# A change to a kernel

A Trainium2 kernel in raw Bass. Each change is traced through the code before it is run; then its result is given, and at the end why.

## The inputs

From the reference program:

~~~python
D_MODEL = 1024
BATCH = 1
SEQ = 512
DEPTH = 2
CHUNK = 64
Q_BLOCK = 128
D_MIX = D_MODEL
N_GROUPS = 4
GROUP_WIDTH = D_MIX // N_GROUPS
HEAD_DIM = 64
GROUP_HEADS = GROUP_WIDTH // HEAD_DIM
MLA_Q_LORA = D_MODEL // 4
MLA_KV_LORA = D_MODEL // 8
MLA_NOPE = HEAD_DIM
MLA_ROPE = HEAD_DIM // 2
MLA_V = HEAD_DIM
ROPE_BASE = 10000.0
DIFF_QK = HEAD_DIM // 2
IDX_HEADS = 8
IDX_DIM = 32
TOPK_MAX = 256
CONV_WIDTH = 3
NUM_BUCKETS = 32
MAX_DISTANCE = 128
N_BIAS_HEADS = 2 * GROUP_HEADS + GROUP_HEADS
NORM_EPS = 1e-6
NEG = -1e30
IN_COLS = sum(w for _, w in IN_SPLITS)
DEPTH_2 = 1
MIX_WIDTH = D_MODEL
N_HEADS = MIX_WIDTH // HEAD_DIM
N_HEADS_B = N_HEADS // 4
N_HEADS_A = N_HEADS - N_HEADS_B
WIDTH_A = N_HEADS_A * HEAD_DIM
WIDTH_B = N_HEADS_B * HEAD_DIM
DILATED_PATTERNS = ((128, 1), (512, 4), (2048, 16))
DIL_BLOCK = 128
MOBA_BLOCK = 256
MOBA_TOPK = 3
MOBA_QCHUNK = 64
N_MEM = 256
CROSS_HEADS = 4
CROSS_HEAD_DIM = D_MODEL // CROSS_HEADS
REL_BUCKETS = 32
def setup_inputs(seed=0):
    out = dict(first_inputs(seed))
    for name, value in second_inputs(seed + 1).items():
        if name != "x":
            out[name + "_2"] = value
    return out
def setup_inputs(seed=0):
    import zlib
    import numpy as np
    out = dict(_drawn_inputs(seed))
    spreads = {}
    factors = {'mla_qa_g': 8.0,
     'mla_kva_g': 7.48,
     'g_out_b_2': 3.321,
     'g_cross_2': 8.0,
     'g_mem_2': 8.0,
     'g_ffn2_2': 3.751}
    for name, (base, spread) in spreads.items():
        noise = np.random.default_rng([zlib.crc32(name.encode()), seed]).standard_normal(out[name].shape)
        drawn = base * np.exp(spread * noise) if base else spread * noise
        out[name] = __import__('jax').numpy.asarray(drawn.astype(out[name].dtype))
    for name, factor in factors.items():
        out[name] = (out[name] * factor).astype(out[name].dtype)
    return out
~~~

## The kernel

This version passes the check below. Parts that the changes do not touch are left out, as marked.

~~~python
from contextlib import ExitStack
import numpy as np
import concourse.bass as bass
from concourse import mybir
P = 128
S = 512
D = 1024
KC = D // P
NT = S // P
NQB = S // P
DEPTH = 2
CHUNK = 64
# ... lines 13 to 17 left out
EPS = 1e-6
NEG = 1e30
TAKEN = -3e38
RING = 4
SLOT = 8 * P
LAYER_SLOTS = 44
# ... lines 24 to 34 left out
F32 = mybir.dt.float32
F32R = mybir.dt.float32r
# ... lines 37 to 43 stand in the diff
          "DB0", "DB1", "DC0", "DC1", "DH0", "DH1") + tuple(f"OUT{c}" for c in range(KC))
TAKE = ("QI0", "QI1", "KR", "KI", "CQ0", "CQ1", "CKV", "BQ0", "BK0", "VT0", "BQ1", "BK1", "VT1", "UK", "UV", "UQ",
        "GT0", "GT1", "GT2", "GT3", "DB0", "VT2", "DB1", "VT3", "SQ0", "SK0", "SQ1", "SK1", "DC0", "DC1",
        "GT4", "GT5", "DH0", "DH1", "GT6", "GT7") + tuple(f"OUT{c}" for c in range(KC))
FILLERS = ("BQ1", "VN0", "BK1", "VT1", "UK0", "UQ0", "UK1", "UQ1", "UQ2", "UV0", "UQ3", "UV1", "GT0", "VN1", "GT1", "GT2", "GT3",
           "DB0", "VT2", "DB1", "VN2", "VT3", "SQ0", "SK0", "VN3", "SQ1", "SK1", "SS0", "DC0", "SR0", "DC1", "SR1",
           "GT4", "GT5", "DH0", "DH1", "GT6", "GT7")
JOBS = ("QI0", "QI1", "KR", "CQ0", "CQ1", "CKV", "BQ0", "BK0", "VT0") + tuple(n for n in FILLERS if n[:2] not in ("VN", "UK", "UV")) \
# ... lines 52 to 55 left out
IDX_JOBS = ("CQ1", "CKV", "BQ0", "BK0")
# ... lines 57 to 65 left out
MIX_WINDOWS = (
    ("Q1", "K1", "VT1"),
    ("Q2", "K2", "VT2"),
    ("Q3", "K3", "VT3", "KV0", "KV1"),
    ("Q4", "K4", "VT4", "KV2", "KV3"),
# ... lines 71 to 73 left out
    ("KV8", "KV9", "KV10", "KV11", "KV12", "KV13"))
MIX_REST, MIX_LAST = "KV14", "KV15"
# ... lines 76 to 82 stand in the diff
    + [MIX_REST, MIX_LAST] + [f"{w}{c}" for w in ("OUT", "CQ", "CO") for c in range(KC)]
V_FIRST = [f"KV{n}" for n in range(KC, 2 * KC, 2)]
THIRD = ("MT1", "MT2", "MSUM")
MIX_JOBS = [name for name in MIX_ORDER if name[:2] != "VN" and name not in V_FIRST and name not in THIRD]
MIX_JOB = {name: FFN1_JOB + FFN_JOBS + n for n, name in enumerate(MIX_JOBS)}
# ... lines 88 to 129 left out
FFN2_JOB = FFN1_JOB + FFN_JOBS + len(MIX_JOBS)
FINAL_JOB = FFN2_JOB + FFN_JOBS
# ... lines 132 to 138 stand in the diff
LOW_LAG = 4
STEPS, B_STEPS, C_STEP = 32, 16, 24
# ... lines 141 to 232 left out
CQ_ENDED = [[int(name[2]) for name, k in fills if name[:2] == "CQ" and k == KC - 1] for fills in CROSS_PLAN]
# ... lines 234 to 239 stand in the diff
    return 4 * (n // (4 * (NQB - 1))) + n % 4, n % (NQB - 1) + 1
# ... lines 241 to 247 left out
def rounded(ap):
    return ap.bitcast(F32R)
def build(nc, x, wstream, params, gains, tab1, tab2, hot1, hot2, rope, ident_in, mem, lines1, lines2, out):
    ctx = ExitStack()
    with ctx:
        place = {}
        def sb(name, shape):
            t = ctx.enter_context(nc.sbuf_tensor(name, shape, F32))
            place[name] = nc.sbuf_base - 4 * int(np.prod(shape[1:]))
            assert int(np.prod(shape[1:])) < S // 2 or place[name] % 128 == 0
            return t
        def over(name, of, shape, word=0):
            return nc.alloc_sbuf_tensor_at(name, shape, F32, offset=place[of] + 4 * word)
        def sem(name):
            return ctx.enter_context(nc.semaphore(name))
# ... lines 263 to 266 left out
        turned = [bank("turned0"), bank("turned1")]
        opsum = [bank("o0"), bank("o1")]
        ring = sb("ring", [P, RING, SLOT])
        wlo = over("wlo", "ring", [P, RING, SLOT])
        whi = sb("whi", [P, 2, SLOT])
        xT = sb("xT", [P, KC, S])
        hhi = sb("hhi", [P, KC, S])
        hlo = sb("hlo", [P, KC, S])
        yT = sb("yT", [P, KC, S])
# ... lines 276 to 287 stand in the diff
        halves = sb("halves", [P, 2])
        par = sb("par", [P, N_PAR])
        gain = sb("gain", [P, N_GAIN])
        gain2 = sb("gain2", [P, KC])
        gnext, last = sb("gnext", [P, KC]), sb("last", [P, 1])
        mhalf = sb("mhalf", [P, 16])
        ms = sb("ms", [P, 16])
        negmax = sb("negmax", [P, 4])
# ... lines 296 to 325 left out
        index = view(NQB - 1, S)
# ... lines 327 to 349 left out
        memsq = memN
# ... lines 351 to 361 left out
        inner_lo = over("inner_lo", "arena", [P, FC, S], inner_at + FC * S)
# ... lines 363 to 368 left out
        xsq_ready, xsq2_ready, xt_done, xt_out, xt_out2 = sem("xsq_ready"), sem("xsq2_ready"), sem("xt_done"), sem("xt_out"), sem("xt_out2")
# ... lines 370 to 383 stand in the diff
        hh_ready, h_ready = sem("hh_ready"), sem("h_ready")
# ... lines 385 to 390 left out
        topk_step = sem("topk_step")
# ... lines 392 to 398 stand in the diff
        beps_ready = sem("beps_ready")
# ... lines 400 to 402 left out
        v_turned, v_copied = sem("v_turned"), sem("v_copied")
        idx_bank = (score[0], score[1], opsum[0], opsum[1])
        V_BANK = (opsum[1], opsum[1], opsum[0], opsum[1])
        x_bank = (proj[0], proj[1], turned[0], turned[1], score[0], score[1], opsum[0], opsum[1])
# ... lines 407 to 415 left out
        ffn_step, inner_done, inner_split = sem("ffn_step"), sem("inner_done"), sem("inner_split")
# ... lines 417 to 423 stand in the diff
        third_done, third_out, o2B_added = sem("third_done"), sem("third_out"), sem("o2B_added")
# ... lines 425 to 429 left out
        B_PARTS = {"BQ0": (bqT, bq_hi, bq_lo), "BK0": (bkT, bk_hi, bk_lo), "BQ1": (bqT, bq_hi, bq_lo), "BK1": (bkT, bk_hi, bk_lo)}
# ... lines 431 to 440 left out
        spread = [tmp[:, :, :].rearrange("p a b -> p (a b)").rearrange("p (a b) -> p a b", b=P),
# ... lines 442 to 456 left out
        def slot_used(eng, n):
            for at, j0, parts in ((FFN1_AT, FFN1_JOB, 0), (FFN2_AT, FFN2_JOB, 2 * KC)):
# ... lines 459 to 462 left out
                if 0 <= m < 3 * KC:
                    if m % 3 < 2:
                        eng.wait_ge(part_done, parts + m // 3 * 2 + m % 3 + 1)
# ... lines 466 to 469 left out
            if name in V_FIRST:
                eng.wait_ge(kv_part, V_FIRST.index(name) + 1)
# ... lines 472 to 477 left out
        def _(sp):
# ... lines 479 to 490 left out
            def save_lines():
                sp.wait_ge(bias_out, 4)
                for n, (heads, lines) in enumerate(((N_B1, lines1), (N_B2, lines2))):
                    sp.dma_start(lines, linebuf[0:heads, n, :]).then_inc(line_saved, 16)
                sp.wait_ge(line_saved, 32)
# ... lines 496 to 504 left out
            for L in range(DEPTH):
                for i in range(LAYER_SLOTS):
# ... lines 507 to 509 left out
                    to = L * LAYER_SLOTS + i + RING
# ... lines 511 to 547 left out
                sp.dma_start(out[t * P:(t + 1) * P, half * S:(half + 1) * S], onat[:, t, half * S:(half + 1) * S])\
                    .then_inc(out_saved, 16)
# ... lines 550 to 556 stand in the diff
            pool.memset(halves[0:HD, 0:1], 1.0).then_inc(ones_set, 1)
            pool.memset(halves[HD:P, 1:2], 1.0).then_inc(ones_set, 1)
            def root(n):
                pool.tensor_tensor(ms[:, 0:n], ms[:, 0:n], mhalf[:, 0:n], ALU.pow).then_inc(root_ready, 1)
            def make_low(s, h, count):
                pool.wait_ge(hi_ready, count)
                return pool.tensor_tensor(rounded(wlo[:, s, :]), ring[:, s, :], whi[:, h, :], ALU.subtract)
# ... lines 564 to 566 left out
            def add_square(ready, count, c):
# ... lines 568 to 570 left out
                pool.tensor_tensor(sq[:, 3, :], sq[:, 0, :] if c == 1 else sq[:, 3, :], sq_last if c == KC - 1 else sq[:, c % 3, :],
                                   ALU.add).then_inc(sq_added, 1)
            def add_squares(n):
                for c in range(1, KC if n < N_FINAL else KC - 1):
                    add_square((n - 1) * KC + c, (n - 1) * (KC - 1) + c, c)
            pool.wait_ge(ones_set, 5)
# ... lines 577 to 584 left out
            def layer(L):
                def prepare_after(name):
                    for i in PREP.get(name, ()):
                        if on_pool(i):
                            make_low(i % RING, half_of(i), L * LAYER_SPLIT + (split_no(i) + 1)).then_inc(pool_lo_ready, 1)
# ... lines 590 to 592 left out
                prepare_after("QI1")
                prepare_after("KR")
                after_low(SLOT_OF["CQ1"])
                pool.wait_ge(krope_moved, L + 1)
                pool.wait_ge(rope_loaded, 16)
                for n in range(2):
# ... lines 599 to 606 stand in the diff
                prepare_after("VT0")
                if L == 0:
# ... lines 609 to 611 left out
                for h in range(4):
                    pool.tensor_tensor(kA[rows, h, :], krope[rows, 0, :], krope[rows, 1, :], ALU.add).then_inc(kA_ready, 1)
                pool.wait_ge(kA_ready, L * 4 + 4)
                def q_rope(h, low):
# ... lines 616 to 620 left out
                    pool.tensor_tensor(qA[rows, h, :], qA[rows, h, :], swq[rows, h, :], ALU.add).then_inc(qA_ready, 1)
                    pool.wait_ge(qA_ready, L * 4 + (h + 1))
                def low_b(name):
# ... lines 624 to 626 left out
                    pool.tensor_tensor(rounded(lo[:, pair, :]), src[:, pair, :], hi[:, pair, :], ALU.subtract).then_inc(b_ready, 1)
                    pool.wait_ge(b_ready, L * 4 + (n + 1))
                def low_c(name):
# ... lines 630 to 632 left out
                    pool.tensor_tensor(rounded(lo[:, pair, :]), src[:, pair, :], hi[:, pair, :], ALU.subtract).then_inc(c_ready, 1)
                def c_bias(a):
# ... lines 635 to 641 left out
                    pool.tensor_tensor(cbias[:, n % 4, 0:width(qb)], index[:, qb - 1, 0:width(qb)],
                                       rising(bias1[:, 8 + 2 * pair + h, :], width(qb)), ALU.add).then_inc(cbias_ready, 1)
# ... lines 644 to 658 left out
            def add_both(L):
                for c in range(1, KC):
# ... lines 661 to 666 left out
                    pool.tensor_tensor(sqg[0], sqg[0], sqg_of(c), ALU.add).then_inc(sqg_added, 1)
# ... lines 668 to 673 left out
            pool.wait_ge(mean_ready, SPREAD_NO[R_FIRST] + 1)
# ... lines 675 to 685 left out
            for s in range(MIX_FILLED):
                if s - 2 in O2_STEP and O2_STEP[s - 2] == GROUP_B - 1:
                    pool.wait_ge(o2sq_ready, GROUP_B)
                    pool.tensor_tensor(o2sqB[:, 0, :], o2sqB[:, 0, :], o2sqB[:, 1, :], ALU.add).then_inc(o2B_added, 1)
                if s - 2 in O2_STEP and O2_STEP[s - 2] > GROUP_B:
# ... lines 691 to 693 left out
                        pool.wait_ge(o2sq_added, p - GROUP_B - 1)
# ... lines 695 to 700 stand in the diff
            pool.wait_ge(mean_ready, SPREAD_NO[R_HEADS] + 1)
            root(2 * NT)
            add_squares(N_CROSS)
            norm_root(SPREAD_NO[R_CROSS])
            add_squares(N_FFN2)
            norm_root(SPREAD_NO[R_FFN2])
            add_squares(N_FINAL)
            norm_root(len(SPREAD_NO) + 2 * DEPTH)
        @block.tensor
        def _(pe):
            pe.wait_ge(ones_set, 1)
# ... lines 712 to 720 left out
            pe.wait_ge(ones_set, 5)
            def add_squares(to, col, chunk, first=False, blocks=NT, weights=None):
                w = ones[:, 0:1] if weights is None else weights
                n = w.shape[1]
                for t in range(blocks):
                    mm = pe.matmul(to[:, col + n * t:col + n * (t + 1)], chunk[:, t * P:(t + 1) * P], w,
                                   start=(first and t == 0), stop=False, skip_group_check=True)
                return mm
            def norm_sum(n):
                pe.wait_ge(sq_added, (n - 1) * (KC - 1) + (KC - 1))
                add_squares(turned[0], 0, sq[:, 3, :], True).then_inc(sum_done, 1)
            def spread_roots(to, factors, rows=P, row0=0, blocks=NT):
                for t in range(blocks):
# ... lines 734 to 742 stand in the diff
                        there(k)
                    cols = slice(k % 8 * P, (k % 8 + 1) * P)
                    for p, (w, v) in enumerate(((whi[:, h, cols], hi), (whi[:, h, cols], lo), (wlo[:, s, cols], hi))):
                        mm = pe.matmul(b, rounded(w), rounded(rhs(v, k)), start=(first and n == 0 and p == 0),
# ... lines 747 to 776 left out
            for L in range(DEPTH):
# ... lines 778 to 838 left out
                def idx_quad(n):
# ... lines 840 to 844 left out
                    for p, (q, k) in enumerate(((idx_hi, idx_hi), (idx_hi, idx_lo), (idx_lo, idx_hi))):
                        for i in range(4):
                            h, qb = idx_unit(n + i)
                            r = 32 * i
                            mm = pe.matmul(idx_bank[i][:, 0:width(qb)], rounded(q[r:r + 32, h // 4, qb * P:(qb + 1) * P]),
                                           rounded(k[r:r + 32, 2, 0:width(qb)]), start=(p == 0), stop=(p == 2))
                            if p == 2:
                                mm.then_inc(idx_done, 1)
                for n, name in enumerate(IDX_JOBS):
                    for k in range(KC):
                        in_chunk(name, k)
# ... lines 856 to 872 stand in the diff
                    for k in range(2):
                        mm = pe.matmul(b[:, :], w[:, (2 * h + k) * P:(2 * h + k + 1) * P], cqn[:, k, :], start=(k == 0), stop=(k == 1))
                    mm.then_inc(job_done, 1)
                def up_k(pair):
                    w, b = raw_slot("UK"), opsum[1]
                    if pair == 0:
                        pe.wait_ge(latent_ready, L * 3 + 3)
                        pe.wait_ge(v_copied, L * 4 + 1)
# ... lines 881 to 897 left out
                def subln_spread(pair):
# ... lines 899 to 901 left out
                    else:
                        pe.wait_ge(spread_ready, L * LAYER_ROOTS + (R_SUBLN + 1))
# ... lines 904 to 923 left out
                def scores(s):
# ... lines 925 to 939 left out
                    def parts(b, q_part, k_part, first, last):
# ... lines 941 to 969 left out
                def pv(s):
# ... lines 971 to 975 left out
                    if g % 8 == 1:
# ... lines 977 to 980 left out
                        if o < 4:
                            pe.wait_ge(v_copied, L * 4 + (o + 1))
# ... lines 983 to 1000 left out
                def out_chunks(c, chunks, wait=False):
# ... lines 1002 to 1006 left out
                    mm = products(proj[bank_of(L, name)][:, :], i % RING, half_of(i), chunks, yhi, ylo, chunk_of,
                                  first=(chunks[0] == Y_ORDER[0]), last=(chunks[-1] == Y_ORDER[-1]),
                                  there=(lambda k: pe.wait_ge(y_ready, L * KC + (Y_ORDER.index(k) + 1))) if wait else None)
# ... lines 1010 to 1024 left out
            def h_there(norm):
                def there(k):
                    if norm == N_FIRST and k == 1:
                        pe.wait_ge(sqg_added, DEPTH * (KC - 2))
                        add_squares(turned[0], NT, sqg[0], True)
                    if norm == N_FIRST and k == SUM_CHUNK:
                        pe.wait_ge(sq_added, (norm - 1) * (KC - 1) + (KC - 1))
                        add_squares(turned[0], 0, sq[:, 3, :]).then_inc(sum_done, 1)
                        pe.wait_ge(sqg_ready, DEPTH * (KC - 1) + 1)
                        add_squares(turned[0], NT, sqg_of(KC - 1)).then_inc(sumg_done, 1)
                    if norm != N_FIRST and k == SUM_CHUNK:
                        norm_sum(norm)
                    pe.wait_ge(h_ready, H_OF[norm] * KC + k + 1)
# ... lines 1038 to 1047 stand in the diff
                def up_jobs(i, first=False):
                    for s in range(4):
# ... lines 1050 to 1058 left out
                with pe.Fori(0, 2) as i:
                    for c in range(4):
                        j = j1 + c
                        pe.wait_ge(job_free[j % 2], i * 2 + j // 2)
                        for u in range(3):
# ... lines 1064 to 1066 left out
                            if c == 0:
                                pe.wait_ge(inner_ready, (r != R_FIRST) * FC + blocks[-1] + 1)
# ... lines 1069 to 1112 left out
            def turn_mem(n):
# ... lines 1114 to 1124 left out
                mm.then_inc(third_done if name in THIRD else job_done, 1)
            def mix_fill(name, k):
# ... lines 1127 to 1130 left out
                elif name[:2] == "VN":
                    turn_v2(int(name[2]))
# ... lines 1133 to 1145 stand in the diff
                    spread_roots(b, spread[0], blocks=MEM // P).then_inc(job_done, 1)
            def scores2(s):
# ... lines 1148 to 1171 left out
            def pv2(s):
                pair, qb = s // 4, QB_ORDER[s % 4]
                if s % 4 == 0:
                    pe.wait_ge(o_free[pair % 2], (PR2 + pair) // 2)
                    pe.wait_ge(v_copied, 4 * DEPTH + pair + 1)
# ... lines 1177 to 1201 left out
            def mixout_chunks(c, chunks, there=False):
# ... lines 1203 to 1206 left out
                mm = products(proj[j % 2][:, :], n % RING, half_of(n), chunks, yhi2, ylo, chunk_of, first=(chunks[0] == 0),
                              last=(chunks[-1] == KC - 1),
                              there=(lambda k: pe.wait_ge(y_ready, KC * DEPTH + k + 1)) if there else None)
# ... lines 1210 to 1305 left out
        def _(act):
# ... lines 1307 to 1310 left out
            def square_x(tok):
                act.wait_ge(x_loaded[tok], 16)
                to = (prob, pT)[tok // 2][:, tok % 2 * 2:tok % 2 * 2 + 2, :].rearrange("p a b -> p (a b)")
# ... lines 1314 to 1369 left out
            for L in range(DEPTH):
# ... lines 1371 to 1373 left out
                def prepare_after(name):
                    for i in PREP.get(name, ()):
                        act.wait_ge(wload[i % RING], L * (16 * LAYER_SLOTS // RING) + 16 * (i // RING + 1))
                        act.wait_ge(job_done, layer_job(L, JOBS[SLOT_JOB[half_before(i)]]) + 1)
                        if i == SLOT_OF["KR"]:
                            at = SLOT_OF["KI"]
                            act.wait_ge(wload[at], L * (16 * LAYER_SLOTS // RING) + 16)
                            act.activation(ring[:, i, :].rearrange("p (k n) -> p k n", n=P)[:, :, 32:64],
                                           ring[:, at, :].rearrange("p (k n) -> p k n", n=P)[:, :, 0:32], ACT.Copy)\
                                .then_inc(kw_ready, 1)
                            act.wait_ge(kw_ready, L + 1)
                        make_high(i % RING, half_of(i))
# ... lines 1386 to 1461 left out
                def subln_diag(pair):
# ... lines 1463 to 1466 left out
                    for h in range(2):
                        for t in range(NT):
                            c = 8 * pair + 2 * t + h
                            ins = act.activation(spread[pair][:, NT * h + t, :], ident[:, :], ACT.Copy, scale=ms[:, c:c + 1])
                    ins.then_inc(spread_ready if pair else diag_ready, 1)
                def high_y(c):
# ... lines 1473 to 1476 left out
                    else:
                        act.wait_ge(y_done, L * 4 + ((2, 3, 6, 7).index(c) + 1))
                    high(yT[:, c, :], yhi[:, c, :], y_hi)
                for s in range(LAST_STEP):
                    if 2 <= s < FILL_STEPS:
                        for g in step_groups(s - 2):
# ... lines 1483 to 1486 left out
                            act.activation(pT[:, g % 4, 0:W], turned[g % 2][:, 0:W], ACT.Copy).then_inc(turn_out, 1)
# ... lines 1488 to 1534 left out
            act.wait_ge(wload[1], 16 * (FFN1_AT // RING + 1))
            act.wait_ge(job_done, FFN1_JOB)
            make_high(1, 1)
            copy_R(SPREAD_NO[R_FIRST] + 1)
            def ffn(j0, n0, f, norm):
                def up_jobs(i):
                    for s in range(2):
                        j = j0 + 2 * s
                        prepare_up(i, 2 * s)
                        act.wait_ge(job_free[j % 2], i * 2 + (j // 2 + 1))
                        act.activation(tanh[:, s, :], tmp[:, s, :], ACT.Tanh, scale=0.5).then_inc(tanh_ready, 1)
                        prepare_up(i, 2 * s + 1)
                        act.wait_ge(inner_done, i * 2 + (f * FC + s + 1))
                        act.activation(rounded(inner_hi[:, bass.ds(i * 2 + s, 1), :].rearrange("p a n -> p (a n)")
                                               if not isinstance(i, int) else inner_hi[:, 2 * i + s, :]),
                                       tmp[:, s, :], ACT.Copy).then_inc(inner_split, 1)
# ... lines 1551 to 1584 left out
            def after_mix(name):
# ... lines 1586 to 1598 left out
                elif what == "MROOT":
                    for c in range(KC):
                        if c < KC - 1:
                            act.wait_ge(memN_ready, c + 1)
# ... lines 1603 to 1626 left out
            def square_heads(p):
# ... lines 1628 to 1630 left out
                to = o2sqB[:, p, :] if p < GROUP_B else sq[:, 0, :] if p == KC - 1 else o2sq[:, min(p - GROUP_B, 1), :]
# ... lines 1632 to 1701 left out
            act.wait_ge(root_ready, R_FINAL + 1)
            for t in range(NT):
                act.wait_ge(final_turned, 2 * t + 1)
                act.activation(onat[:, t, 0:S], final_bank[2 * t][:, :], ACT.Copy, scale=ms[:, t:t + 1]).then_inc(onat_ready[0], 1)
            act.wait_ge(par_loaded, 16 * (DEPTH + 1))
        @block.vector
        def _(dve):
            def make_low(s, h, count):
                dve.wait_ge(hi_ready, count)
                dve.tensor_tensor(rounded(wlo[:, s, :]), ring[:, s, :], whi[:, h, :], ALU.subtract).then_inc(lo_ready, 1)
# ... lines 1712 to 1717 left out
            def low_y(count, c, high=yhi2):
                dve.wait_ge(y_hi, count)
                dve.tensor_tensor(rounded(ylo[:, c, :]), yT[:, c, :], high[:, c, :], ALU.subtract).then_inc(y_ready, 1)
            def mean_squares(src, parts):
                for to, src_at, n, size in parts:
                    ins = dve.tensor_scalar(ms[:, to:to + n], src[:, src_at:src_at + n], 1.0 / size, EPS, ALU.mult, ALU.add)
                return ins
            def spread_diag(r, to, columns):
                dve.wait_ge(root_ready, r + 1)
# ... lines 1727 to 1737 stand in the diff
                    dve.wait_ge(turn_done, free_after)
            def row_min(i, W, src, bias):
                dve.tensor_tensor_reduce(prob[:, i, 0:W], src[:, 0:W], bias, 1.0, 3e38, ALU.add, ALU.min,
                                         negmax[:, i:i + 1]).then_inc(min_ready, 1)
            def residual(j_done, j, c, scale):
                dve.wait_ge(job_done, j_done)
                dve.scalar_tensor_tensor(xT[:, c, :], proj[j % 2][:, :], scale, xT[:, c, :], ALU.mult, ALU.add)\
# ... lines 1745 to 1754 left out
            for n, c in enumerate(X_ORDER):
                dve.wait_ge(hh_ready, n + 1)
                dve.scalar_tensor_tensor(rounded(hlo[:, c, :]), xT[:, 0, :] if c == 0 else x_bank[c][:, :],
                                         par[:, P_NORM + c:P_NORM + c + 1], hhi[:, c, :],
                                         ALU.mult, ALU.subtract).then_inc(h_ready, 1)
            copy_x(3).then_inc(xt_out, 1)
            dve.wait_ge(x_loaded[2], 16)
            dve.tensor_tensor_reduce(pT[:, 0:2, :].rearrange("p a b -> p (a b)"), xnat[:, 2, :], xnat[:, 2, :],
                                     1.0, 0.0, ALU.mult, ALU.add, ms[:, 2:3]).then_inc(xsq2_ready, 1)
            dve.wait_ge(xsq_ready, 3)
# ... lines 1765 to 1771 stand in the diff
            for L in range(DEPTH):
                def prepare_after(name):
                    for i in PREP.get(name, ()):
                        if not on_pool(i):
                            make_low(i % RING, half_of(i), L * LAYER_SPLIT + (split_no(i) + 1))
# ... lines 1777 to 1783 left out
                for i in range(2):
                    a = P_LAM + 64 * i
                    dve.tensor_tensor_reduce(lamtmp[:, 32 * i:32 * i + 32],
                                             par[:, a:a + 32], par[:, a + 32:a + 64], 1.0, 0.0,
                                             ALU.mult, ALU.add, lam[:, i:i + 1]).then_inc(lam_step, 1)
                dve.wait_ge(R_ready, L + 1)
                def low_idx(n):
                    src = qidxT[:, n, :] if n < 2 else kidxT
                    dve.wait_ge(idx_hi_ready, L * 3 + (n + 1))
                    dve.tensor_tensor(rounded(idx_lo[:, n, :]), src, idx_hi[:, n, :], ALU.subtract).then_inc(idx_lo_ready, 1)
# ... lines 1794 to 1819 left out
                for i, name in enumerate(IDX_JOBS):
                    for n in IDX_OF[i]:
# ... lines 1822 to 1825 left out
                        if n < NQB - 1:
                            dve.tensor_scalar(index[:, qb - 1, 0:W], relu[:, n % 4, 0:W], w, None, ALU.mult).then_inc(idx_added, 1)
                        else:
                            dve.wait_ge(idx_added, L * IDX_UNITS + (n - 2))
                            dve.scalar_tensor_tensor(index[:, qb - 1, 0:W], relu[:, n % 4, 0:W], w, index[:, qb - 1, 0:W],
                                                     ALU.mult, ALU.add).then_inc(idx_added, 1)
                    if not IDX_OF[i]:
                        dve.wait_ge(idx_added, L * IDX_UNITS + IDX_UNITS)
                        for qb in range(1, NQB):
                            dve.memset(index[0:CHUNK, qb - 1, width(qb) - CHUNK:width(qb)], -NEG).then_inc(topk_step, 1)
                        topk_half(0)
                        dve.wait_ge(latsum_done, L + 1)
# ... lines 1838 to 1844 stand in the diff
                dve.tensor_tensor(lam[:, 6:7], par[:, P_SUBLN:P_SUBLN + 1], par[:, P_LCOMP:P_LCOMP + 1], ALU.mult).then_inc(lam_ready, 1)
                dve.wait_ge(lam_ready, L * 3 + 2)
                dve.tensor_tensor(lam[:, 5:6], lam[:, 4:5], par[:, P_LINIT:P_LINIT + 1], ALU.subtract).then_inc(lam_ready, 1)
# ... lines 1848 to 1851 left out
                for n, name in enumerate(B_NAMES[:2]):
                    src, hi, lo = B_PARTS[name]
                    dve.wait_ge(bhi_ready, L * 4 + (n + 1))
                    dve.tensor_tensor(rounded(lo[:, 0, :]), src[:, 0, :], hi[:, 0, :], ALU.subtract).then_inc(b_ready, 1)
                dve.wait_ge(spread_done, L * 2 + 2)
                for c in range(3):
                    t = cqn[:, c, :] if c < 2 else ckvn
                    dve.scalar_tensor_tensor(t, t, par[:, P_QA + c:P_QA + c + 1], turned[1 - c // 2][:, :], ALU.mult, ALU.mult)\
                        .then_inc(latent_ready, 1)
# ... lines 1861 to 1874 left out
                def row_mins(s):
                    scores_there(L * LAYER_SM + (2 * s + 2), L * LAYER_GR + groups_before(s - 1) if s >= 2 else None)
                    if 2 * s in cbias_users:
                        dve.wait_ge(cbias_ready, L * len(cbias_users) + (cbias_users.index(2 * s) + 2))
# ... lines 1879 to 1881 left out
                def row_scales(s):
# ... lines 1883 to 1885 left out
                    if s < B_STEPS:
# ... lines 1887 to 1891 left out
                        dve.scalar_tensor_tensor(prob[:, i, 0:W], prob[:, i + 1, 0:W], r, prob[:, i, 0:W],
                                                 ALU.mult, ALU.add).then_inc(scaled_ready, 2)
# ... lines 1894 to 2009 left out
            def ffn(j0, n0, f, next_norm):
                s0 = split_no(n0)
                def up_jobs(i, first=False):
                    for s in range(2):
# ... lines 2014 to 2016 left out
                        scaled(tmp[:, s, :], proj[j % 2][:, :], R[:, :]).then_inc(job_free[j % 2], 1)
# ... lines 2018 to 2023 left out
                        dve.wait_ge(tanh_ready, c + (DEPTH * 8 + f * FC + 1))
# ... lines 2025 to 2031 left out
                        dve.tensor_tensor(tmp[:, s, :], tmp[:, s, :], R[:, :], ALU.mult).then_inc(inner_done, 1)
# ... lines 2033 to 2036 left out
                def low_inner(c, s):
# ... lines 2038 to 2040 left out
                    dve.tensor_tensor(rounded(at(inner_lo)), tmp[:, s, :], at(inner_hi), ALU.subtract).then_inc(inner_ready, 1)
# ... lines 2042 to 2067 left out
            mean_squares(turned[0], ((0, 0, NT, D),))
            dve.tensor_scalar(ms[:, NT:2 * NT], turned[0][:, NT:2 * NT], 1.0 / D, None, ALU.mult).then_inc(meang_step, 1)
# ... lines 2070 to 2076 stand in the diff
                dve.scalar_tensor_tensor(xT[:, c, :], xT[:, c, :], gain_of(G_FIRST)(c), turned[0][:, :], ALU.mult, ALU.mult)
            ffn(FFN1_JOB, FFN1_AT, 0, N_MIX)
            norm(N_MIX, R_MIX, lambda: make_low2(PAIR_AT + 1))
            dve.wait_ge(R_ready, DEPTH + 2)
            def after_mix(name):
                j, what = MIX_JOB.get(name), name.rstrip("0123456789")
                if what in ("Q", "K", "VT"):
                    n = int(name[-1])
                    dve.wait_ge(job_done, j + 1)
                    if what == "VT" and n >= 2:
                        dve.wait_ge(v_turned, 4 * DEPTH + n - 1)
# ... lines 2088 to 2091 left out
                if what == "MSUM":
                    dve.wait_ge(third_done, 3)
                    mean_squares(opsum[1], ((0, 0, MEM // P, D),)).then_inc(third_out, 1)
                if what == "MROOT":
                    dve.wait_ge(job_done, j + 1)
                    for c in range(KC):
                        dve.scalar_tensor_tensor(memN[:, c, :], memT[:, c, :], gain_of(G_MEM)(c), proj[j % 2][:, 0:MEM],
                                                 ALU.mult, ALU.mult)\
                            .then_inc(*((memN_ready, 1) if c < KC - 1 else (job_free[j % 2], 1)))
            def low_qk(name):
                which, n = "QK".index(name[0]), int(name[1:])
                dve.wait_ge(qkhi_ready, 2 * n + which + 1)
                dve.tensor_tensor(rounded((qlo2, klo2)[which][:, n % 2, :]), (qT2, kT2)[which][:, n % 2, :],
                                  (qhi2, khi2)[which][:, n % 2, :], ALU.subtract).then_inc(qk_ready, 1)
# ... lines 2106 to 2108 left out
            def low_heads(p):
                c = PAIR_ORDER[p]
                dve.wait_ge(y_hi, KC * DEPTH + p - GROUP_B + 1)
                dve.scalar_tensor_tensor(rounded(ylo[:, c, :]), yT[:, c, :], gain_of(G_OUT)(c), yhi2[:, c, :],
                                         ALU.mult, ALU.subtract).then_inc(y_ready, 1)
# ... lines 2114 to 2342 left out
~~~

## The check

Each version is built for the chip and then run in the instruction-level simulator with its race detector on. The run must end, and the outputs must be finite and agree with the reference within bounds. A version can fail by a data race, a semaphore race, a deadlock, NaN or inf, wrong values, a read of memory that it has not written, or a refusal by the build. The simulator fills memory that was never written with NaN and refuses most reads of bytes that still belong to an earlier tile.

## Change 1, to the kernel above

~~~diff
--- before.py
+++ after.py
@@ -37,7 +37,7 @@
 ALU = mybir.AluOpType
 ACT = mybir.ActivationFunctionType
 PRE_JOBS = 0
-WARM = 13
+WARM = 12
 X_ORDER = (1, 0, 2, 3, 4, 5, 6, 7)
 STREAM = ("QI0", "QI1", "KI", "KR", "CQ0", "CQ1", "CKV", "BQ0", "BQ1", "BK0", "BK1", "SQ0", "SQ1", "SK0", "SK1",
           "VT0", "VT1", "VT2", "VT3", "GT0", "GT1", "GT2", "GT3", "UQ", "UK", "UV", "GT4", "GT5", "GT6", "GT7",
@@ -76,7 +76,7 @@
 PAIR_ORDER = (6, 7, 0, 1, 2, 3, 4, 5)
 GROUP_B = 2
 MIX_GUESTS = {"Q1": {2: "VN0", 4: "MT0"}, "K1": {4: "MT1"}, "VT1": {4: "MT2"}, "Q2": {1: "VN1", 4: "MT3"},
-              "K2": {0: "MSUM", 2: "MSUM", 4: "MSUM", 6: "MSUM"}, "Q3": {1: "VN2", 4: "MROOT"}, "Q4": {1: "VN3"},
+              "K2": {0: "MSUM"}, "Q3": {1: "VN2", 4: "MROOT"}, "Q4": {1: "VN3"},
               "Q5": {1: "VN4"}, "Q6": {1: "VN5"}, "Q7": {1: "VN6"}, "KV8": {1: "VN7"}}
 MIX_ORDER = ["Q0", "K0", "VT0"] + [part for names in MIX_WINDOWS for name in names
                                    for part in (*dict.fromkeys(MIX_GUESTS.get(name, {}).values()), name)] \
@@ -132,7 +132,7 @@
 GROUP2 = 6
 IDX_UNITS = 8 * (NQB - 1)
 IDX_AT = ((0, 0), (0, 4), (1, 0), (1, 4), (2, 0), (2, 4))
-LATENT_AT = ((2, 5), (2, 7), (3, 1))
+LATENT_AT = ((2, 7), (3, 1))
 IDX_OF = [[4 * m + g for m, (job, k) in enumerate(IDX_AT) if job == i for g in range(4)] for i in range(len(IDX_JOBS))]
 LAYER_SM, LAYER_GR, LAYER_PAIRS = 64, 48, 6
 SUM_CHUNK, SPREAD_CHUNK = 5, 3
@@ -234,6 +234,7 @@
 R_NORM, R_LATENT, R_SUBLN, LAYER_ROOTS = 0, 1, 2, 3
 R_FIRST, R_MIX, R_MEM, R_HEADS, R_CROSS, R_FFN2, R_FINAL = range(DEPTH * LAYER_ROOTS, DEPTH * LAYER_ROOTS + 7)
 N_FIRST, N_MIX, N_CROSS, N_FFN2, N_FINAL = range(DEPTH, DEPTH + 5)
+SPLIT_AT = [L * LAYER_ROOTS + r for L in range(DEPTH) for r in (R_NORM, R_LATENT)] + [R_FIRST, R_MIX, R_CROSS, R_FFN2]
 H_OF = {N_FIRST: 2, N_MIX: 3, N_CROSS: 4, N_FFN2: 5}
 SM2, GR2, PR2 = DEPTH * LAYER_SM, DEPTH * LAYER_GR, DEPTH * LAYER_PAIRS
 def idx_unit(n):
@@ -276,12 +277,14 @@
         ylo = over("ylo", "yT", [P, KC, S])
         R = sb("R", [P, S])
         ident = sb("ident", [P, P])
-        ones = sb("ones", [P, P])
+        filled = sb("filled", [P, P])
+        ones = over("ones", "filled", [P, P])
         prob = sb("prob", [P, 4, S])
         sq = prob
         pT = sb("pT", [P, 4, S])
         tanh = sb("tanh", [P, 2, S])
         tmp = sb("tmp", [P, 2, S])
+        factors = over("factors", "tmp", [P, 2, S]), over("factors2", "tanh", [P, 2, S])
         sqg = [tanh[:, 0, :], tanh[:, 1, :], pT[:, 1, :], tmp[:, 0, :], tmp[:, 1, :]]
         sq_last = pT[:, 0, :]
         arena = sb("arena", [P, ARENA])
@@ -370,14 +373,14 @@
         x0_out, x1_out, rope_loaded = sem("x0_out"), sem("x1_out"), sem("rope_loaded")
         bias_done, bias_out = sem("bias_done"), sem("bias_out")
         tab_loaded = [sem("tab1_loaded"), sem("tab2_loaded")]
-        ones_set, line_saved = sem("ones_set"), sem("line_saved")
+        ones_filled, ones_set, line_saved = sem("ones_filled"), sem("ones_set"), sem("line_saved")
         bias1_loaded, bias2_loaded, mem_loaded = sem("bias1_loaded"), sem("bias2_loaded"), sem("mem_loaded")
         bias1_masked, zero2_set, gain2_ready = sem("bias1_masked"), sem("zero2_set"), sem("gain2_ready")
         job_done = sem("job_done")
         job_free = [sem("job_free0"), sem("job_free1")]
         sq_ready, sq_added, sum_done = sem("sq_ready"), sem("sq_added"), sem("sum_done")
         mean_ready, root_ready = sem("mean_ready"), sem("root_ready")
-        spread_ready, spread_done = sem("spread_ready"), sem("spread_done")
+        spread_ready, spread_done, split_step = sem("spread_ready"), sem("spread_done"), sem("split_step")
         R_ready = sem("R_ready")
         sqg_ready, sqg_added, sumg_done = sem("sqg_ready"), sem("sqg_added"), sem("sumg_done")
         meang_step, R1_ready = sem("meang_step"), sem("R1_ready")
@@ -392,7 +395,8 @@
         mask_ready, cbias_ready = sem("mask_ready"), sem("cbias_ready")
         bhi_ready, b_ready, chi_ready, c_ready = sem("bhi_ready"), sem("b_ready"), sem("chi_ready"), sem("c_ready")
         krope_moved, krope_step, kA_ready = sem("krope_moved"), sem("krope_step"), sem("kA_ready")
-        latsq_ready, latsum_done, latent_ready = sem("latsq_ready"), sem("latsum_done"), sem("latent_ready")
+        latsq_ready, latsq_added = sem("latsq_ready"), sem("latsq_added")
+        latsum_done, latent_ready = sem("latsum_done"), sem("latent_ready")
         rope_step, qA_ready = sem("rope_step"), sem("qA_ready")
         up_done, up_out = sem("up_done"), sem("up_out")
         tanh_ready, gate_ready = sem("tanh_ready"), sem("gate_ready")
@@ -417,7 +421,7 @@
         inner_ready = sem("inner_ready")
         o2sq_ready, o2sq_added, o2sum_done = sem("o2sq_ready"), sem("o2sq_added"), sem("o2sum_done")
         heads_ready = sem("heads_ready")
-        memsq_ready, memN_ready = sem("memsq_ready"), sem("memN_ready")
+        memsq_ready, memsq_added, memN_ready = sem("memsq_ready"), sem("memsq_added"), sem("memN_ready")
         memhi_ready, memlo_ready = sem("memhi_ready"), sem("memlo_ready")
         qkhi_ready, qk_ready = sem("qkhi_ready"), sem("qk_ready")
         cqhi_ready, cq_ready, ckhi_ready, ck_ready = sem("cqhi_ready"), sem("cq_ready"), sem("ckhi_ready"), sem("ck_ready")
@@ -550,7 +554,9 @@
             sp.wait_ge(out_saved, 16 * 8)
         @block.gpsimd
         def _(pool):
-            pool.memset(ones[:, :], 1.0).then_inc(ones_set, 1)
+            pool.memset(filled[:, :], 1.0).then_inc(ones_filled, 1)
+            pool.wait_ge(ones_filled, 1)
+            pool.tensor_copy(rounded(ones[:, :]), filled[:, :]).then_inc(ones_set, 1)
             pool.memset(halves[:, :], 0.0).then_inc(ones_set, 1)
             pool.memset(mhalf[:, :], -0.5).then_inc(ones_set, 1)
             pool.wait_ge(ones_set, 3)
@@ -599,8 +605,11 @@
                     pool.tensor_tensor(krope[rows, n, :], krope[rows, n, :], ropes[rows, n, :], ALU.mult).then_inc(krope_step, 1)
                 pool.wait_ge(krope_step, L * 2 + 2)
                 prepare_after("CQ0")
-                for name in IDX_JOBS[:3]:
-                    prepare_after(name)
+                prepare_after("CQ1")
+                pool.wait_ge(latsq_ready, L * 3 + 2)
+                pool.tensor_tensor(sq[:, 0, :], sq[:, 0, :], sq[:, 1, :], ALU.add).then_inc(latsq_added, 1)
+                prepare_after("CKV")
+                prepare_after("BQ0")
                 pool.wait_ge(mean_ready, L * 2 + 2)
                 root(2 * NT)
                 prepare_after(IDX_JOBS[3])
@@ -695,6 +704,13 @@
                     pool.tensor_tensor(o2sq[:, 0, :], o2sq[:, 0, :], o2sq[:, 1, :], ALU.add).then_inc(o2sq_added, 1)
                 for name in MIX_ENDED[s]:
                     mix_low(name)
+                    if name in ("MT1", "MT2", "MT3"):
+                        n = int(name[2])
+                        pool.wait_ge(memsq_ready, n + 1)
+                        if n > 1:
+                            pool.wait_ge(memsq_added, n - 1)
+                        pool.tensor_tensor(memsq[:, 0:2, :], memsq[:, 0:2, :], memsq[:, 2 * n:2 * n + 2, :], ALU.add)\
+                            .then_inc(memsq_added, 1)
                     if name == "MSUM":
                         pool.wait_ge(third_out, 3)
                         root(MEM // P)
@@ -734,9 +750,13 @@
                     mm = pe.matmul(to[row0:row0 + rows, t * P:(t + 1) * P], ones[:, 0:rows], factors[:, t, :],
                                    start=True, stop=True)
                 return mm
+            def spread_parts(to, parts):
+                for p in range(2):
+                    mm = pe.matmul(to[:, :], rounded(ones[:, :]), rounded(parts[:, p, :]), start=(p == 0), stop=(p == 1))
+                return mm
             def norm_spread(r):
                 pe.wait_ge(spread_ready, r + 1)
-                spread_roots(turned[1], spread[0]).then_inc(spread_done, 1)
+                spread_parts(turned[1], factors[0]).then_inc(spread_done, 1)
             def products(b, s, h, blocks, hi, lo, rhs, first=True, last=True, there=None):
                 for n, k in enumerate(blocks):
                     if there is not None:
@@ -856,17 +876,18 @@
                         if (n, k) in IDX_AT:
                             idx_quad(4 * IDX_AT.index((n, k)))
                         if (n, k) in LATENT_AT:
-                            c = LATENT_AT.index((n, k))
-                            pe.wait_ge(latsq_ready, L * 3 + (c + 1))
-                            mm = add_squares(turned[0], NT * (c // 2), sq[:, c, :], c == 0)
-                            if c == 2:
-                                mm.then_inc(latsum_done, 1)
+                            if (n, k) == LATENT_AT[0]:
+                                pe.wait_ge(latsq_added, L + 1)
+                                add_squares(turned[0], 0, sq[:, 0, :], True)
+                            else:
+                                pe.wait_ge(latsq_ready, L * 3 + 3)
+                                add_squares(turned[0], NT, sq[:, 2, :]).then_inc(latsum_done, 1)
                 for k in range(KC):
                     in_chunk("VT0", k)
-                    if k == 0:
+                    if k == 2:
                         pe.wait_ge(spread_ready, L * LAYER_ROOTS + (R_LATENT + 1))
-                        spread_roots(turned[1], spread[0][:, 0:NT, :])
-                        spread_roots(turned[0], spread[0][:, NT:2 * NT, :]).then_inc(spread_done, 1)
+                        spread_parts(turned[1], factors[0])
+                        spread_parts(turned[0], factors[1]).then_inc(spread_done, 1)
                 def up_q(h):
                     w, b = raw_slot("UQ"), proj[bank_of(L, f"UQ{h}")]
                     bank_free(f"UQ{h}")
@@ -1038,10 +1059,10 @@
                 return there
             def spread_there(r):
                 def there(k):
-                    if k == (SPREAD_CHUNK if r != R_FIRST else SPREAD_CHUNK + 1):
+                    if k == (SPREAD_CHUNK if r != R_FIRST else SPREAD_CHUNK + 2):
                         norm_spread(r)
                         if r == R_FIRST:
-                            spread_roots(turned[0], spread[0][:, NT:2 * NT, :]).then_inc(R1_ready, 1)
+                            spread_parts(turned[0], factors[1]).then_inc(R1_ready, 1)
                 return there
             def ffn(j0, n0, norm, r):
                 s0 = low_no(n0)
@@ -1133,13 +1154,11 @@
                 elif name[:2] == "MT":
                     turn_mem(int(name[2]))
                 elif name == "MSUM":
-                    if k == 0:
-                        pe.wait_ge(v_copied, 4 * DEPTH + 2)
-                    pe.wait_ge(memsq_ready, k + 1)
-                    for c in (2 * k, 2 * k + 1):
+                    pe.wait_ge(v_copied, 4 * DEPTH + 2)
+                    pe.wait_ge(memsq_added, 3)
+                    for c in range(2):
                         mm = add_squares(opsum[1], 0, memsq[:, c, :], c == 0, MEM // P)
-                    if k == KC // 2 - 1:
-                        mm.then_inc(third_done, 1)
+                    mm.then_inc(third_done, 1)
                 else:
                     b = bank2(MIX_JOB[name])
                     pe.wait_ge(spread_ready, R_MEM + 1)
@@ -1727,11 +1746,27 @@
                 for i, c in enumerate(columns):
                     ins = dve.tensor_scalar(to[:, i, :], ident[:, :], ms[:, c:c + 1], None, ALU.mult)
                 return ins
+            def diagonal(to, c):
+                return dve.tensor_tensor(rounded(to).rearrange("p (t c) -> p t c", c=P),
+                                         ident[:, :].unsqueeze(1).broadcast_to([P, NT, P]),
+                                         ms[:, c:c + NT].unsqueeze(2).broadcast_to([P, NT, P]), ALU.mult)
+            def spread_two(r, n, columns):
+                step = 2 * SPLIT_AT.index(r)
+                dve.wait_ge(root_ready, r + 1)
+                dve.tensor_copy(rounded(ms[:, 2 * NT:2 * NT + n]), ms[:, 0:n]).then_inc(split_step, 1)
+                dve.wait_ge(split_step, step + 1)
+                dve.tensor_tensor(ms[:, 0:n], ms[:, 0:n], ms[:, 2 * NT:2 * NT + n], ALU.subtract).then_inc(split_step, 1)
+                for i, c in enumerate(columns):
+                    diagonal(factors[i][:, 0, :], 2 * NT + c)
+                    if i == 0:
+                        dve.wait_ge(split_step, step + 2)
+                    ins = diagonal(factors[i][:, 1, :], c)
+                ins.then_inc(spread_ready, 1)
             def norm(n, r, second):
                 second()
                 dve.wait_ge(sum_done, n)
                 mean_squares(turned[0], ((0, 0, NT, D),)).then_inc(mean_ready, 1)
-                spread_diag(r, spread[0], range(NT)).then_inc(spread_ready, 1)
+                spread_two(r, NT, (0,))
             def scores_there(n, free_after):
                 dve.wait_ge(score_done, n)
                 if free_after is not None:
@@ -1765,7 +1800,7 @@
             dve.wait_ge(xsq2_ready, 1)
             dve.tensor_scalar(ms[:, 0:NT], ms[:, 0:NT], 1.0 / D, EPS, ALU.mult, ALU.add).then_inc(mean_ready, 1)
             copy_x(2).then_inc(xt_out, 1)
-            spread_diag(R_NORM, spread[0], range(NT)).then_inc(spread_ready, 1)
+            spread_two(R_NORM, NT, (0,))
             dve.wait_ge(gain_loaded, 16)
             dve.tensor_tensor(gain2[:, :], gain[:, G_FIRST:G_FIRST + KC], gain[:, G_FFN1:G_FFN1 + KC], ALU.mult)\
                 .then_inc(gain2_ready, 1)
@@ -1838,7 +1873,7 @@
                         mean_squares(turned[0], ((0, 0, NT, 256), (NT, NT, NT, 128))).then_inc(mean_ready, 1)
                         for n in range(1, TOPK_FIRST):
                             topk_half(n)
-                        spread_diag(L * LAYER_ROOTS + R_LATENT, spread[0], range(2 * NT)).then_inc(spread_ready, 1)
+                        spread_two(L * LAYER_ROOTS + R_LATENT, 2 * NT, (0, NT))
                     out_of(name, *early[name])
                 dve.wait_ge(lam_exp, L + 1)
                 dve.tensor_tensor(lam[:, 4:5], lam[:, 3:4], lam[:, 2:3], ALU.subtract).then_inc(lam_ready, 1)
@@ -2070,7 +2105,7 @@
             dve.wait_ge(meang_step, 1)
             dve.scalar_tensor_tensor(ms[:, NT:2 * NT], ms[:, 0:NT], EPS, ms[:, NT:2 * NT], ALU.mult, ALU.add)\
                 .then_inc(mean_ready, 1)
-            spread_diag(R_FIRST, spread[0], [*range(NT, 2 * NT), *range(NT)]).then_inc(spread_ready, 1)
+            spread_two(R_FIRST, 2 * NT, (NT, 0))
             dve.wait_ge(R_ready, DEPTH + 1)
             def norm_first(c):
                 dve.wait_ge(R1_ready, 1)
~~~

### Trace

1. The hunks in order.
- `WARM` 13 to 12: only a count of warm-up work.
- `MIX_GUESTS["K2"]`: four MSUM places become one.
- `LATENT_AT` loses (2,5).
- New `SPLIT_AT`, a list of eight root numbers.
- `filled` takes the place of `ones`, and `ones` lies over it. `factors` lies over `tmp` and over `tanh`.
- New semaphores: `ones_filled`, `split_step`, `latsq_added`, `memsq_added`.
- Pool: fills and rounds the ones, adds sq[1] into sq[0], and adds the memsq pairs.
- PE: `spread_parts` (two float32r matmuls, N=512) replaces the four-block spreads at the norms, at the latent root and at R_FIRST. The latent sum, the MSUM fill and two spread places change.
- DVE: `diagonal` and `spread_two` replace `spread_diag` at the norms, at the latent root and at R_FIRST.

2. Ones. Pool writes `filled`, waits for `ones_filled` 1, then copies onto the same bytes as float32r with `ones_set` +1. The memset of `halves` is the next increment, and 3 and 5 keep their totals. PE's `wait_ge(ones_set, 1)` is met by the copy, which comes first on the Pool queue. The value 1.0 survives rounding, so the plain fp32 uses of `ones` keep their result. SBUF size does not grow.

3. Arithmetic of the spread. `spread_two` copies n roots rounded to `ms[:, 8:8+n]`. With n=8 it ends at column 16, the width of `ms`. It then subtracts in place, leaving root minus high part. `diagonal(to, c)` views 512 columns as [P,4,128] and multiplies the broadcast identity by ms[c..c+3] along the last dimension, so block t holds diag(ms[:, c+t]). With ones [128,128] as the stationary operand, the output at column t*128+q is the root of token q of block t in every row, the layout of the old spread. The sum of p=0 (start) and p=1 (stop) restores nearly fp32 precision. The high part is already rounded, so its diagonal is exact. The output is 512 fp32, one bank. Both inputs and the output are SBUF and begin at partition 0.

4. Read-after-write on DVE. The Trainium skill's page on VectorE perf modes says that DRAIN does not protect a same-engine read. The subtract waits for step+1, the high diagonal follows that wait, and the low diagonal waits for step+2. For i=1 both waits are past. The last diagonal carries the `spread_ready` increment, and the earlier ones precede it in strict FIFO.

5. Does step = 2*index match the order of execution? Roots 0, 1, 3, 4, 6, 7, 10, 11 give steps 0 to 14. The layer norms are 0 and 3, latent is 1 and 4, first is 6, mix is 7, cross is 10 and FFN2 is 11. That is time order, each adding exactly 2. The final norm has no entry, and ACT reads `ms` directly for it. Whether DVE calls `norm` there is in left-out lines.

6. Columns 8 to 15 of `ms`: ACT's `subln_diag(1)` reads them for c=8..15. Its `spread_ready` lets PE spread, and the y values of that pair feed the output and the next norm's sum, for which DVE waits. The overwrite is later. Latent L=0 writes 8 to 15 before sub-norm means exist. Mem works within columns 0 to 7.

7. Latent sum. ACT writes sq[0], sq[1] and sq[2] with `latsq_ready` 3L+1 to 3L+3. Pool waits for 3L+2 and adds sq[1] to sq[0]; PE waits for `latsq_added` L+1 at (2,7), then 3L+3 at (3,1). The first has start on block 0, clearing the bank's bits. Columns 4 to 7 then find clear bits and overwrite, as the PSUM page states. `latsum_done` still comes from the last matmul. Could Pool's wait stall CQ1? `prepare_after("CQ1")` precedes it, and the square reads the finished CQ1 output, while PE goes on with CKV. No printed line makes that square depend on Pool's later lows.

8. Latent spread. R_LATENT now fills `tmp` and also `tanh`. Is `tanh` in use? The gate jobs come after VT0 in `JOBS`. PE reads both factors at VT0, k=2, so a gate's tanh write, behind its `job_done`, follows the read. The old four-block calls sent roots 0..3 to turned[1] and 4..7 to turned[0]; (0, NT) keeps that.

9. MSUM. For MT1, Pool waits for `memsq_ready` 2 and adds chunks 2,3 to 0,1. For MT2 it waits for 3 and `memsq_added` 1. For MT3 it waits for 4 and `memsq_added` 2. PE waits for `memsq_added` 3 and sums two chunks of 256 columns, covering all eight. `third_done` rises once, as before. DVE's writes of memN follow MROOT, which PE issues after that wait, so Pool's reads are ordered.

10. Can MSUM at (K2,0) block its own supplier? MT3 sits at (Q2,4), four chunks earlier. With `GROUP2 = 6`, if that is the number of chunks per step, Q2's chunks 0 to 5 are one step and K2's 0 falls into the next, so the MT3 work is in a finished step. The plan and ACT's squares are left out. The `v_copied` wait for VN1 at (Q2,1) is kept.

11. R_FIRST. `(NT, 0)` sends roots 4..7 to turned[1] and 0..3 to turned[0], as before. `tanh` holds sqg[0] and sqg[1]. PE reads sqg[0] before the matmuls that raise `sumg_done`, and the mean of columns NT..2NT needs those sums.

12. The second spread reads `tanh`. ACT's first FFN tanh write waits for `job_free`, which DVE raises after `R_ready`. `R_ready` rests on `spread_done`, which rises before the turned[0] spread has ended. Is the write ordered behind that read? If the spread lies inside the job whose completion DVE waits for, `job_done` closes it. If it lies in the next job, that `job_done` does not; an `R1_ready` wait before `scaled` would. The lines of both `up_jobs` that decide are left out. The copy of R and the scaling stand between, while PE needs only two matmuls.

13. Plain norms now fill `tmp[:, 1, :]` too, where only `tmp[:, 0, :]` was written. ACT's FFN uses are waited for by `inner_split`; DVE's own come before `inner_ready`, for which PE's down jobs wait, and DVE waits for their `job_done`.

14. Forecast: no printed line shows a fault. Counts, columns, banks and operand forms agree. The riskiest new access is PE's read of `tanh` at R_FIRST against ACT's first tanh write, closed by `job_done` only if the unseen job placement agrees; an unordered pair there would be a data race. A pass is the likelier outcome.

Verdict before the run: it passes the check (chance of passing: 66 in 100).

### Result

The version failed with a data race.

~~~text
RaceCondition: Single-core race (core 0)
WRITE(tanh) without proper synchronization with prior op READ(factors2_53) which is PE instruction #3114, but this WRITE is only synchronized with PE instructions through #3113.
Prior Instruction I-4911 :  PE Matmult out=[dt.float32@turned0_set:[[512, 128], [1, 512]]] in=[dt.float32r@factors2_53_set:[[1024, 128], [1, 512]], dt.float32r@ones_51_set:[[128, 128], [1, 128]]] start_tensor_calc=True stop_tensor_calc=False tile_size=(128, 128) tile_position=(0, 0) 
Current Instruction I-10147 : ACT Activation wait:S[job_free0]>=48 out=[dt.float32@tanh_set:[[1024, 128], [1, 512]]] in=[dt.float32@tmp_set:[[1024, 128], [1, 512]], 0, 0.5, 0] func=ActivationFunctionType.Tanh  update:S[tanh_ready]++1
~~~

## Trying a fix

Step 12 found it: PE #3114 is the `p == 0` matmul of `spread_parts(turned[0], factors[1])`, and #3113 likely the one raising `spread_done`. ACT's tanh write, behind `job_free0` 48, knows only the latter. ACT needs a wait for `R1_ready`; the latent spread already ends with `spread_done`.

~~~diff
--- before.py
+++ after.py
@@ -1556,4 +1556,5 @@
             make_high(1, 1)
             copy_R(SPREAD_NO[R_FIRST] + 1)
+            act.wait_ge(R1_ready, 1)
             def ffn(j0, n0, f, norm):
                 def up_jobs(i):
~~~

`R1_ready` rises with the last matmul that reads `factors[1]`, so every later ACT write of `tanh` follows both reads. PE waits for nothing between the two spreads, so the new wait should not deadlock, and the semaphore rises only once. The wait stands before the loop. The remaining risk is a fault in the mix, cross or FFN2 parts that this race hid, such as the wider use of `tmp` or the memory sums. Chance of passing: 82 in 100.

The patched version passed the check.

The run confirms that the unordered pair is closed and that no second fault hid behind it in this check; the patched version was not run on a chip. The patch cures the fault with one wait on an increment that PE already makes, and every part of the change stays. It gives up only the overlap of ACT's work after `copy_R` with the second R_FIRST spread.

## Why change 1 failed

Engines run in parallel and only semaphores order them, as the Trainium skill's architecture overview states. A signal raised by one PE matmul says nothing of the matmuls issued after it.

Before the change the second factors lay in `spread[0][:, NT:2 * NT, :]`, which is in `tmp`. That spread never read `tanh`, so ACT's write could not meet it.

The missing order is real on a chip too. Whether ACT would overtake two matmuls there is unclear.

The trace in hindsight. Step 12 found the exact pair and noted that `spread_done` rises too early. It then left the order to an unseen "job placement", and step 14 forecast a pass.

The printed code narrows that placement. `h_there` takes the sum of N_FIRST at `k == SUM_CHUNK`, which is 5. The changed R_FIRST spread also stands at 5 (`SPREAD_CHUNK + 2`), while the other norms that this `spread_there` serves spread at `SPREAD_CHUNK`, 3, which is below 5. Those norms must spread in a later job than the sum. R_FIRST likely does the same, and then the first job's `job_done` cannot cover its spread.

For `R1_ready`, the only printed wait is in `norm_first(c)`, before an xT update, while the printed `scaled(...)` reads `proj` and `R`, neither of which the second spread writes. Step 12's remark that PE needs only two matmuls speaks of timing and orders nothing.

Step 8's conclusion on the latent root stands by its own reason: the gate jobs come after VT0, so a gate's `job_done` follows both spreads.

To carry over. When a scratch buffer is laid over one that another engine writes, check that the semaphore chain to that write starts at the last read, or at a later matmul that completes after it, and not at an earlier one. If the trace finds a signal raised before the last read, it must name another chain that the writer follows, directly or through other engines, before it may call the pair ordered.
